# Hybrid recurrent, Fourier and convolution block with a 32-expert mixture

A Trainium2 kernel in Tile, and a series of changes to it. Each change is traced through the code, then its result is given.

One large SBUF tile `B` is cut by word offsets into 18 weight slots and many smaller regions that are reused as the work moves on; eight PSUM banks hold all matrix products. `sp` streams the weights, `pe` multiplies and transposes, `dve` and `act` do most of the elementwise work, and `pool` fills, broadcasts and starts some loads. Modulation vectors come from `gemv_a` and `gemv`, whose result rows in `bank[7]` are added to bias rows kept in `BMR`. A loop over the experts then gathers rows, applies gate, up and down projections and scatters them back into `Y`, and the last step normalises `Y` and multiplies it by `FGB`. Under `tc.manual_schedule()` the code's own order counts, and tracked reads and writes of the shared words supply the waits.

## The inputs

The reference program's inputs, by name, type and shape:

~~~text
x: float32 [1, 256, 1024]
c: float32 [1, 1024]
ctx: float32 [1, 256, 1024]
c_ctx: float32 [1024]
w_mod: float32 [1, 1024, 6144]
b_mod: float32 [1, 6144]
norm1_g: float32 [1, 1024]
norm2_g: float32 [1, 1024]
w_in: float32 [1, 1024, 1536]
b_in: float32 [1, 1536]
conv_a_w: float32 [1, 2, 4, 256]
conv_a_b: float32 [1, 2, 256]
w_rg_r: float32 [1, 2, 4, 64, 64]
b_rg_r: float32 [1, 2, 4, 64]
w_rg_i: float32 [1, 2, 4, 64, 64]
b_rg_i: float32 [1, 2, 4, 64]
rg_lambda: float32 [1, 2, 256]
w_pool: float32 [1, 4, 64, 64]
b_pool: float32 [1, 4, 64]
pool_scale: float32 [1, 256]
w_four: float32 [1, 4, 64, 64]
b_four: float32 [1, 4, 64]
conv_d_w: float32 [1, 31, 256]
conv_d_b: float32 [1, 256]
ln_d_g: float32 [1, 256]
ln_d_b: float32 [1, 256]
w_pw: float32 [1, 256, 256]
b_pw: float32 [1, 256]
w_out: float32 [1, 1024, 1024]
b_out: float32 [1, 1024]
w_router: float32 [1, 1024, 32]
b_router: float32 [1, 32]
w_gu: float32 [1, 32, 1024, 2048]
b_gu: float32 [1, 32, 2048]
w_down: float32 [1, 32, 1024, 1024]
b_down: float32 [1, 32, 1024]
final_norm_g: float32 [1024]
~~~

## The kernel

This version passes the check below. Parts that the changes do not touch are left out, as marked.

~~~python
import numpy as np
import concourse.bass as bass
import concourse.tile as tile
from concourse import mybir
F32 = mybir.dt.float32
BF16 = mybir.dt.bfloat16
I32 = mybir.dt.int32
AF = mybir.ActivationFunctionType
ALU = mybir.AluOpType
ENG = mybir.EngineType
PSUM = bass.MemoryType.PSUM
P = 128
D = 1024
L = 256
KT = D // P
NE = 32
TOPK = 4
EPS = 1e-6
CAP = 64
MORE = 32
SLOT = 2048
NSLOT = 18
NUN = 6
NPAIR = NSLOT // 2
W_OUT = [12, 13, 10, 11]
MODS = [0, 2, 3, 1, 9]
RING = [1, 0, 7, 4, 2, 3, 5, 6, 8]
SHIFT = 4096.0
WINDOWS = (2, 4, 8, 16)
NTAP = 31
_VEC = {}
_n = 0
for _name, _w in (("c", 8), ("cc", 8), ("n1", 8), ("b_in", 12), ("caw", 16), ("cab", 4), ("br", 4), ("bi", 4),
                  ("lam", 4), ("bp", 2), ("ps", 2), ("bf", 2), ("cdw", 62), ("cdb", 2), ("lg", 2), ("lb", 2),
                  ("bpw", 2), ("brt", 32), ("n2", 8), ("bo", 8), ("invw", 2), ("edge", 32), ("n2s", 8)):
    _VEC[_name] = (_n, _n + _w)
    _n += _w
NVEC = _n
M0 = NSLOT * SLOT
O_ID, O_IOTA, O_POSM, O_GATE, O_VEC = M0, M0 + 128, M0 + 384, M0 + 448, M0 + 512
O_FGB, O_G2B, O_H = M0 + 768, M0 + 1792, M0 + 2304
O_XE, O_XET, O_P, O_PG, O_S = M0 + 4352, M0 + 4864, M0 + 5376, M0 + 5888, M0 + 6144
O_GH, O_TH, O_UP, O_AT, O_O = M0 + 6656, M0 + 7168, M0 + 7680, M0 + 8192, M0 + 8704
O_VP, O_VPG, O_VS, O_VO, O_VXT = M0 + 9728, M0 + 9856, M0 + 10112, M0 + 10368, M0 + 11392
O_O2 = M0 + 11904
O_G2D = M0 + 12928
O_CL, O_SL, O_CS, O_ONE, O_BD, O_RC = M0 + 768, M0 + 1280, M0 + 1792, M0 + 2048, M0 + 2176, M0 + 3712
O_U32 = M0 + 4224
O_WPW, O_WRT, O_BM, O_SC = M0 + 4352, M0 + 4864, M0 + 5120, M0 + 7680
O_XA, O_GA, O_XB, O_XC = M0 + 7936, M0 + 8978, M0 + 9490, M0 + 10034
O_V, O_VT, O_ACC, O_TAP, O_PT = M0 + 10546, M0 + 11118, M0 + 11630, M0 + 12142, M0 + 12654
O_LB, O_ACC2 = M0 + 13744, M0 + 13808
O_SM = M0 + 14192
WORDS = M0 + 14448
O_XN, O_POS, O_MATS = M0 + 7936, M0 + 12032, M0 + 13312
O_BR, O_BP = M0 + 2176, M0 + 768
O_RT = M0 + 10546
def tile_hybrid_moe(tc, x, ctx, vec, mats, const, pos_col, pos_row, rows, bias, w_mod, w_in, w_out,
                    w_gu, w_down, out):
    nc = tc.nc
    pe, dve, act, pool, sp = nc.tensor, nc.vector, nc.scalar, nc.gpsimd, nc.sync
    with tc.tile_pool(name="big", bufs=1) as big, tc.tile_pool(name="acc", bufs=1, space=PSUM) as acc_pool, \
            tc.manual_schedule():
        B = big.tile([P, WORDS], F32, name="B")
        T = big.tile([96, 3072], BF16, name="T")
        E3 = big.tile([96, NE], BF16, name="E3")
        UB = big.tile([P, P], BF16, name="UB")
        OB = big.tile([P, P], BF16, name="OB")
        MB = big.tile([P, 2, NE], BF16, name="MB")
        CNT = big.tile([1, NE + 1], I32, name="CNT")
        bank = [acc_pool.tile([P, 512], F32, name=f"bank{i}") for i in range(8)]
        def R(off, n):
            return B[:, off:off + n]
        def slot(i):
            return R(i * SLOT, SLOT)
        ident = R(O_ID, 128)
        VEC = R(O_VEC, NVEC)
        def v(name, i=0, n=1):
            a, _ = _VEC[name]
            return VEC[:, a + i:a + i + n]
        half = lambda b, t: bank[b][:, 256 * t:256 * t + 256]
        cols2 = [slice(512 * q, 512 * q + 512) for q in range(2)]
        X = slot(17).rearrange("p (c d) -> p c d", c=2)
        CTX = slot(16).rearrange("p (c d) -> p c d", c=2)
        XT = slot(16).rearrange("p (k n) -> p k n", k=KT)
        YT = slot(17).rearrange("p (k n) -> p k n", k=KT)
        UT = R(14 * SLOT, 4096).rearrange("p (k n) -> p k n", k=KT)
        W_1 = R(8 * SLOT, 8 * 768).rearrange("p (k n) -> p k n", k=KT)
        W_2 = R(11 * SLOT, 8 * 768).rearrange("p (k n) -> p k n", k=KT)
        BMR = R(O_BM, 2048)
        BMA = BMR[:, 512:1024].rearrange("p (h n) -> p h n", h=2)
        MB_, MC_, RWN = (BMR[:, 512 * i:512 * i + 512] for i in (2, 3, 0))
        pos1, pos2 = R(O_POS, 512), R(O_POS + 512, 512)
        rsel = R(O_POS + 1024, 384).rearrange("p (b n) -> p b n", b=3)
        SC = R(O_SC, 256).rearrange("p (k m) -> p k m", k=KT)
        SM = R(O_SM, 256)
        epsc, onec = SM[:, 0:1], SM[:, 3:4]
        MATS = R(O_MATS, 768)
        BD = R(O_BD, 1536).rearrange("p (i n) -> p i n", i=12)
        ONE = R(O_ONE, 128)
        CS = R(O_CS, 256).rearrange("p (b n) -> p b n", b=2)
        CL = R(O_CL, 512).rearrange("p (c n) -> p c n", c=2)
        SL = R(O_SL, 512).rearrange("p (c n) -> p c n", c=2)
        U32 = R(O_U32, 128)
        WPW = R(O_WPW, 512).rearrange("p (k n) -> p k n", k=2)
        WRT = R(O_WRT, 256).rearrange("p (k n) -> p k n", k=KT)
        BR = R(O_BR, 768)
        BP = R(O_BP, 1152).bitcast(BF16).rearrange("p (j n) -> p j n", j=3)
        G1c, GBc, A2c, SH2c = SM[:, 44:52], SM[:, 52:60], SM[:, 200:208], SM[:, 8:16]
        A2s, SH2s = SM[:, 208:216], SM[:, 216:224]
        dve.memset(pos1[64:128, :], 0.0)
        dve.memset(pos2, 0.0)
        dve.memset(SC, 0.0)
        pool.memset(epsc, EPS)
        pool.memset(onec, 1.0)
        pool.memset(rsel, 0.0)
        for c in range(2):
            for h in range(2):
                r0 = 64 * c + 32 * h
                pool.memset(rsel[r0:r0 + 1, c, 64 * h:64 * h + 64], 1.0)
        pool.memset(BMR, 0.0)
        def load_mod(i):
            if i < KT:
                h, q = divmod(i, 4)
                for kl in range(2):
                    r0 = (2 * q + kl) * P
                    sp.dma_start(slot(i)[:, 1024 * kl:1024 * kl + 1024].rearrange("p (t n) -> p t n", t=2),
                                 w_mod[r0:r0 + P, 0:2048].rearrange("p (t h n) -> p t h n", t=2, h=2)[:, :, h, :])
            else:
                b, k = divmod(i, KT)
                sp.dma_start(slot(MODS[(i - KT) % 5]), w_mod[k * P:(k + 1) * P, b * 2048:(b + 1) * 2048])
        def load_in1(k):
            sp.dma_start(W_1[:, k, 0:256], w_in[k * P:(k + 1) * P, 0:256])
            sp.dma_start(W_1[:, k, 256:768], w_in[k * P:(k + 1) * P, 1024:1536])
        def load_in2(k):
            sp.dma_start(W_2[:, k, :], w_in[k * P:(k + 1) * P, 256:1024])
        sp.dma_start(ident, const[:, 0:128])
        sp.dma_start(VEC, vec)
        sp.dma_start(pos1[0:64, :], pos_col)
        for g in range(4):
            sp.dma_start(pos2[32 * g:32 * g + 1, :], pos_row[g:g + 1, :])
        sp.dma_start(BR, bias)
        sp.dma_start(CTX, ctx.rearrange("(c p) d -> p c d", p=P))
        sp.dma_start(X, x.rearrange("(c p) d -> p c d", p=P))
        for i in range(4):
            load_mod(i)
        for g in range(4):
            pool.dma_start(BMR[32 * g:32 * g + 1, :], rows[g:g + 1, :])
            pool.dma_start(BMR[32 * g + 1:32 * g + 2, 512:1024], rows[g:g + 1, 512:1024])
        for k in range(4):
            load_in1(k)
        sp.dma_start(U32, const[:, 128:256])
        for i in range(4, 8):
            load_mod(i)
        for k in range(4, 8):
            load_in1(k)
        t16 = SM[:, 16:32]
        sp_a, sp_b, sp_c, sp_d = (SM[:, 176 + 4 * i:180 + 4 * i] for i in range(4))
        act.activation(t16, v("c", 0, 16), AF.Tanh, scale=0.5)
        act.activation(sp_a, v("lam", 0, 4), AF.Abs)
        act.activation(sp_a, sp_a, AF.Exp, scale=-1.0)
        act.activation(SM[:, 1:2], epsc, AF.Sqrt)
        for h in range(2):
            dve.tensor_copy(rsel[0:64, 2, 64 * h:64 * h + 64], ident[0:64, 0:64])
        dve.scalar_tensor_tensor(t16, t16, 1.0, v("c", 0, 16), op0=ALU.add, op1=ALU.mult)
        for s in range(2):
            dve.tensor_scalar(SC[:, :, s], t16[:, 8 * s:8 * s + 8], 0.5, None, op0=ALU.mult)
        def rsqrt_newton(y, w, t):
            act.activation(y, w, AF.Sqrt)
            dve.reciprocal(y, y)
            dve.tensor_tensor(out=t, in0=y, in1=y, op=ALU.mult)
            dve.tensor_tensor(out=t, in0=t, in1=w, op=ALU.mult)
            dve.tensor_scalar(t, t, -0.5, 1.5, op0=ALU.mult, op1=ALU.add)
            dve.tensor_tensor(out=y, in0=y, in1=t, op=ALU.mult)
        pe.matmul(bank[0], rsel[:, 2, :], pos1, start=True, stop=True)
        for c in range(2):
            pe.matmul(bank[1 + c], rsel[:, c, :], pos2, start=True, stop=True)
        ss, rs, tn = SM[:, 32:36], SM[:, 36:40], SM[:, 40:44]
        XNS = [R(O_XN + 1024 * i, 1024) for i in range(4)]
        pair = lambda t, s: t[:, 2 * s:2 * s + 2]
        def norm1_sq(s, src):
            for c in range(2):
                act.activation(XNS[2 * s + c], src[:, c, :], AF.Square, accum_out=ss[:, 2 * s + c:2 * s + c + 1])
        def norm1(s, src):
            dve.tensor_scalar(pair(ss, s), pair(ss, s), 1.0 / D, EPS, op0=ALU.mult, op1=ALU.add)
            rsqrt_newton(pair(rs, s), pair(ss, s), pair(tn, s))
            act.activation(XNS[2 * s + 1], src[:, 1, :], AF.Copy, scale=rs[:, 2 * s + 1:2 * s + 2])
            dve.tensor_scalar(XNS[2 * s], src[:, 0, :], rs[:, 2 * s:2 * s + 1], None, op0=ALU.mult)
        def transposes(s, k2):
            ps = bank[3 + k2]
            for dk in range(2):
                k = 2 * k2 + dk
                for c in range(2):
                    pe.transpose(ps[:, dk * 256 + c * P:dk * 256 + (c + 1) * P],
                                 XNS[2 * s + c][:, k * P:(k + 1) * P], ident)
        def turned(s, k2, eng):
            dst, src = UT[:, 2 * k2:2 * k2 + 2, (1 - s) * 256:(2 - s) * 256], bank[3 + k2].rearrange("p (k n) -> p k n", k=2)
            if eng is act:
                act.activation(dst, src, AF.Copy)
            else:
                dve.tensor_copy(dst, src)
        def turned_x(k):
            dve.tensor_scalar(UT[:, k, 256:512], half(3 + k // 2, k % 2), A1c[:, k:k + 1], S1c[:, k:k + 1],
                              op0=ALU.mult, op1=ALU.add)
        def raw(k2):
            ps = bank[4 + k2 % 2]
            for dk in range(2):
                k = 2 * k2 + dk
                for c in range(2):
                    pe.transpose(ps[:, dk * 256 + c * P:dk * 256 + (c + 1) * P], X[:, c, k * P:(k + 1) * P], ident)
        def raw_keep(k2):
            ps = bank[4 + k2 % 2]
            act.activation(XT[:, 2 * k2:2 * k2 + 2, :], ps.rearrange("p (k n) -> p k n", k=2), AF.Copy)
        A1c, S1c = SM[:, 208:224], SM[:, 224:240]
        A1v = A1c.rearrange("p (s h q j) -> p s h j q", s=2, h=2, q=2)
        S1v = S1c.rearrange("p (s h q j) -> p s h j q", s=2, h=2, q=2)
        N1v = v("n1", 0, 8).rearrange("p (h q j) -> p h j q", h=2, q=2)
        def gemv_a(i):
            w = slot(i)
            for kl in range(2):
                k = 2 * (i % 4) + kl
                for g in range(4):
                    pe.matmul(bank[7][32 * g:32 * g + 32, 0:256], SC[:, k, :], w[:, kl * 1024 + g * 256:kl * 1024 + g * 256 + 256],
                              start=(k == 0), stop=(k == KT - 1))
        def mod_rows(h):
            dve.tensor_tensor(out=BMA[:, h, :], in0=bank[7][:, 0:256], in1=BMA[:, h, :], op=ALU.add)
        def mod_turn(h, tb):
            for j in range(2):
                pe.transpose(tb[:, j * P:(j + 1) * P], BMA[:, h, j * P:(j + 1) * P], ident)
        def mod_cols(h, tb):
            tc_ = tb[:, 0:256].rearrange("p (j g s) -> p j g s", j=2, g=4)
            for s in range(2):
                dve.scalar_tensor_tensor(A1v[:, s, h], tc_[:, :, 2:4, s], 1.0, N1v[:, h], op0=ALU.add, op1=ALU.mult)
                dve.tensor_copy(S1v[:, s, h], tc_[:, :, 0:2, s])
        def modulate(k, s, eng):
            dst = UT[:, k, (1 - s) * 256:(2 - s) * 256]
            a, b = A1c[:, 8 * s + k:8 * s + k + 1], S1c[:, 8 * s + k:8 * s + k + 1]
            if eng is act:
                act.activation(dst, dst, AF.Identity, scale=a, bias=b)
            else:
                eng.tensor_scalar(dst, dst, a, b, op0=ALU.mult, op1=ALU.add)
        def gemv(i):
            b, k = divmod(i, KT)
            w = slot(MODS[(i - KT) % 5])
            for g in range(4):
                pe.matmul(bank[7][32 * g:32 * g + 32, :], SC[:, k, :], w[:, g * 512:(g + 1) * 512],
                          start=(k == 0), stop=(k == KT - 1))
            if i + 5 < 24:
                load_mod(i + 5)
        def load_out(q):
            sp.dma_start(slot(W_OUT[q]).rearrange("p (k n) -> p k n", k=2),
                         w_out[256 * q:256 * q + 256, :].rearrange("(k p) n -> p k n", p=P))
        def w_out_k(k):
            return slot(W_OUT[k // 2])[:, (k % 2) * 1024:(k % 2) * 1024 + 1024]
        iota = R(O_IOTA, 256)
        dve.memset(OB, 1.0)
        for j in range(3):
            dve.tensor_copy(BP[:, j, :], BR)
            if j < 2:
                dve.tensor_tensor(out=BR, in0=BR, in1=BP[:, j, :], op=ALU.subtract)
        E32 = SM[:, 64:96]
        for q in range(4):
            dve.tensor_copy(E32[32 * q:32 * q + 32, :], ident[0:32, 0:32])
        dve.tensor_copy(E3, E32[0:96, :])
        for j in range(3):
            for b in range(4):
                pool.dma_start(T[32 * j:32 * j + 32, 768 * b:768 * b + 768], BP[32 * b:32 * b + 32, j, :])
        norm1_sq(1, CTX)
        norm1(1, CTX)
        for c in range(2):
            dve.tensor_tensor(out=X[:, c, 0:512], in0=X[:, c, 0:512], in1=bank[1 + c], op=ALU.add)
            dve.tensor_tensor(out=X[:, c, 512:1024], in0=X[:, c, 512:1024], in1=bank[0], op=ALU.add)
        for k2 in range(4):
            transposes(1, k2)
        norm1_sq(0, X)
        turned(1, 0, dve)
        turned(1, 1, dve)
        norm1(0, X)
        turned(1, 2, act)
        turned(1, 3, act)
        for i in range(4):
            gemv_a(i)
        mod_rows(0)
        for k2 in range(2):
            transposes(0, k2)
        mod_turn(0, bank[0])
        mod_cols(0, bank[0])
        for k2 in range(2, 4):
            transposes(0, k2)
        for k in range(4):
            turned_x(k)
            modulate(k, 1, pool if k % 2 else act)
        turned(0, 2, act)
        turned(0, 3, dve)
        raw(0)
        raw(1)
        raw_keep(0)
        raw_keep(1)
        dve.tensor_copy(UB, U32)
        sp.dma_start(MATS, mats[:, 0:768])
        for k in range(8):
            load_in2(k)
        sp.dma_start(CS, const[:, 768:1024].rearrange("p (b n) -> p b n", b=2))
        sp.dma_start(CL[:, 0, :], const[:, 256:512])
        sp.dma_start(SL[:, 0, :], const[:, 512:768])
        sp.dma_start(WPW, mats[:, 768:1280].rearrange("p (k n) -> p k n", k=2))
# ... lines 307 to 309 left out
        XA_, DD = (0, 1), (8, 9, 10, 11)
# ... lines 311 to 324 left out
        def tiles(ns, ks):
            for k in ks:
                for n in ns:
                    proj(n, k)
# ... lines 329 to 372 left out
        MV = MATS.rearrange("p (i n) -> p i n", i=12)
        for h in range(2):
            dve.tensor_copy(BD[64 * h:64 * h + 64, :, 64 * h:64 * h + 64], MV[64 * h:64 * h + 64, :, :])
        XA = R(O_XA, 1042).rearrange("p (t n) -> p t n", t=2)
# ... lines 377 to 379 left out
        V = R(O_V, 572).rearrange("p (t n) -> p t n", t=2)
        XB = R(O_XB, 544).rearrange("p (t n) -> p t n", t=2)
# ... lines 382 to 388 left out
        def bin_(n):
            return v("b_in", n, 1)
        def xa_view(t):
            return XA[:, t, 3:521].rearrange("p (s l) -> p s l", s=2)[:, :, 0:256]
        def two(ap):
            return ap.rearrange("p (s l) -> p s l", s=2)
        VT = R(O_VT, 512).rearrange("p (t n) -> p t n", t=2)
# ... lines 396 to 412 left out
        def lru_gates(i):
            d, t = order[i]
            n = 2 * d + t
            for q in range(2):
                pe.matmul(bank[2 * (i % 2) + q], BD[:, 4 * q + n, :], sets[i][0], start=True, stop=True)
        def lru_tanh(i):
            d, t = order[i]
            n = 2 * d + t
            for q in range(2):
                act.activation(sets[i][1 + q], bank[2 * (i % 2) + q], AF.Tanh, scale=0.5, bias=brh[:, 4 * q + n:4 * q + n + 1])
            act.activation(sets[i][3], sets[i][1], AF.Tanh, scale=sp2[:, n:n + 1], bias=sp2[:, n:n + 1])
            act.activation(sets[i][1], sets[i][1], AF.Exp, scale=sp4n[:, n:n + 1], bias=sp4n[:, n:n + 1])
        def lru_mid(i):
            xc, r, ig, a = sets[i]
            dve.scalar_tensor_tensor(a, r, 1.0, a, op0=ALU.add, op1=ALU.mult)
            dve.scalar_tensor_tensor(ig, ig, 1.0, xc, op0=ALU.add, op1=ALU.mult)
            dve.scalar_tensor_tensor(r, a, -2.0, a, op0=ALU.add, op1=ALU.mult)
            act.activation(a, a, AF.Copy, scale=-1.0, bias=1.0)
        def lru_sqrt(i):
            act.activation(sets[i][1], sets[i][1], AF.Sqrt, scale=-0.25)
        def lru_scan(i):
            xc, r, ig, a = sets[i]
            d, _ = order[i]
            dve.tensor_tensor(out=ig, in0=r, in1=ig, op=ALU.mult)
            if d == 0:
                dve.tensor_tensor_scan(xc, a, ig, 0.0, op0=ALU.mult, op1=ALU.add)
            else:
                dve.tensor_tensor_scan(xc[:, ::-1], a[:, ::-1], ig[:, ::-1], 0.0, op0=ALU.mult, op1=ALU.add)
        ACC = R(O_ACC, 512).rearrange("p (t n) -> p t n", t=2)
# ... lines 442 to 456 left out
        def taps_sum():
            for t in range(2):
                dve.tensor_tensor(out=sums[t, 0], in0=sums[t, 0], in1=sums[t, 1], op=ALU.add)
        GA, XC = R(O_GA, 512), R(O_XC, 512)
        Z = R(8 * SLOT, 1024).rearrange("p (c t n) -> p c t n", c=2, t=2)
        GU = R(8 * SLOT + 1024, 512)
        RC = R(O_RC, 512).rearrange("p (t n) -> p t n", t=2)
        VC, SQ, SI = R(O_VT, 512), R(O_XC, 512), R(O_TAP, 512)
        hlf = lambda ap, t: ap[:, 256 * t:256 * t + 256]
        def out_mm(k, first=False):
            for i in range(KT):
                pe.matmul(half(i // 2, i % 2), w_out_k(k)[:, i * P:(i + 1) * P], YT[:, k, :],
                          start=(first and i % 2 == 0), stop=False)
# ... lines 470 to 498 left out
        def load_to(n):
            while nxt[0] < min(n, NE * NUN):
                e, u = stream[nxt[0]]
                load_unit(nxt[0], e, u, e == NE - 1)
                nxt[0] += 1
        ln_b = (5, 4)
        def ln_mean(t):
            pe.matmul(half(ln_b[t], 0), ONE, ACC[:, t, :], start=True, stop=True)
            dve.tensor_tensor(out=hlf(VC, t), in0=ACC[:, t, :], in1=half(ln_b[t], 0), op=ALU.subtract)
            act.activation(hlf(SQ, t), hlf(VC, t), AF.Square)
        def ln_var(t):
            pe.matmul(half(ln_b[t], 0), ONE, hlf(SQ, t), start=True, stop=True)
            act.activation(hlf(SQ, t), half(ln_b[t], 0), AF.Sqrt, bias=epsc)
        def ln_scale(t):
            dve.tensor_tensor(out=hlf(VC, t), in0=hlf(VC, t), in1=hlf(SQ, t), op=ALU.mult)
            dve.tensor_scalar(hlf(VC, t), hlf(VC, t), lgh[:, t:t + 1], lgh[:, 2 + t:3 + t], op0=ALU.mult, op1=ALU.add)
        def gemvs(*ks):
            for i in ks:
                gemv(i)
# ... lines 518 to 560 left out
        gemvs(13, 14, 15)
        dve.tensor_tensor(out=MB_, in0=bank[7], in1=MB_, op=ALU.add)
        for t in range(2):
            for q, M in enumerate((CL, SL)):
# ... lines 565 to 575 left out
        PT = R(O_PT, 1088).rearrange("p (b n) -> p b n", b=4)
# ... lines 577 to 613 left out
        for j in range(4):
            pe.transpose(bank[4][:, j * P:(j + 1) * P], MB_[:, j * P:(j + 1) * P], ident)
        out_mm(4, first=True)
        act.activation(SI, VC, AF.Tanh)
# ... lines 618 to 651 left out
        for t in range(2):
            hf, hb_ = sets[2 * t][0][:, 256:512], sets[2 * t + 1][0][:, 0:256]
            dve.tensor_tensor(out=hf, in0=hf, in1=hb_, op=ALU.add)
            dve.scalar_tensor_tensor(YT[:, t, :], hf, 0.5, GA[:, 256 * t:256 * t + 256], op0=ALU.mult, op1=ALU.mult)
        dve.tensor_tensor(out=MC_, in0=bank[7], in1=MC_, op=ALU.add)
        out_mm(6)
        for j in range(4):
            pe.transpose(bank[7][:, j * P:(j + 1) * P], MC_[:, j * P:(j + 1) * P], ident)
        LB = R(O_LB, 32)
        for k in range(KT):
# ... lines 662 to 674 left out
        H = R(O_H, 2048).rearrange("p (c d) -> p c d", c=2)
        N = [[bank[4 + 2 * c + q] for q in range(2)] for c in range(2)]
        Y = [[bank[2], bank[3]], [bank[6], bank[7]]]
        rt = R(O_RT, 572)
        LT = rt[:, 0:256]
        LG = rt[:, 256:320].rearrange("p (c e) -> p c e", c=2)
        M8 = rt[:, 320:336].rearrange("p (c e) -> p c e", c=2)
        MK = rt[:, 336:400].rearrange("p (c e) -> p c e", c=2)
        EX = rt[:, 400:464].rearrange("p (c e) -> p c e", c=2)
        nm, sm, rsm = rt[:, 464:466], rt[:, 466:468], rt[:, 468:470]
        jk = R(O_ACC, 512)
        GT = R(O_GATE, 64).rearrange("p (c e) -> p c e", c=2)
        PM = R(O_POSM, 64).rearrange("p (c e) -> p c e", c=2)
        LR = bank[1][:, 0:64].rearrange("p (c e) -> p c e", c=2)
        CN = bank[1][:, 128:160]
        pos = bank[1][:, 256:320].rearrange("p (c e) -> p c e", c=2)
        def finish(b):
            for i in (2 * b, 2 * b + 1):
                for k in range(2):
                    pe.matmul(half(b, i % 2), w_out_k(k)[:, i * P:(i + 1) * P], YT[:, k, :],
                              start=False, stop=(k == 1 and i % 2 == 1))
            for i in (2 * b, 2 * b + 1):
                dve.scalar_tensor_tensor(XT[:, i, :], half(b, i % 2), G1c[:, i:i + 1], XT[:, i, :],
                                         op0=ALU.mult, op1=ALU.add)
        def natural(i):
            for c in range(2):
                pe.transpose(N[c][i // 4][:, (i % 4) * P:(i % 4 + 1) * P], XT[:, i, c * P:(c + 1) * P], ident)
        def seed(c):
            for i in range(KT):
                pe.matmul(Y[c][i // 4][:, (i % 4) * P:(i % 4 + 1) * P], XT[:, i, c * P:(c + 1) * P], ident,
                          start=(i % 4 == 0), stop=False)
        def logits(k):
            g = k % 4
            pe.matmul(bank[0][32 * g:32 * g + 32, 0:256], WRT[:, k, :], XT[:, k, :], start=(k < 4), stop=(k >= 4))
        def squares(b, q, a, z):
            for c in range(2):
                act.activation(jk[:, a:z], N[c][q][:, a:z], AF.Square, scale=D ** -0.5, accum_out=ssq[:, b, c:c + 1])
# ... lines 712 to 751 left out
        def gates(c):
            dve.tensor_tensor_reduce(out=EX[:, c, :], in0=EX[:, c, :], in1=MK[:, c, :], op0=ALU.mult, op1=ALU.add,
                                     scale=1.0, scalar=0.0, accum_out=sm[:, c:c + 1])
            dve.reciprocal(rsm[:, c:c + 1], sm[:, c:c + 1])
            dve.tensor_scalar(GT[:, c, :], EX[:, c, :], rsm[:, c:c + 1], None, op0=ALU.mult)
# ... lines 757 to 762 left out
        FGB, G2B = R(O_FGB, 1024), R(O_G2B, 512)
        pool.partition_broadcast(G2B, MC_[96:97, :])
        pool.partition_broadcast(G2B[0:64, :], MC_[64:65, :])
        for q in range(2):
            pool.partition_broadcast(FGB[:, 512 * q:512 * q + 512], RWN[64 + 32 * q:65 + 32 * q, :])
        G2D = R(O_G2D, 512).rearrange("p (q n) -> p q n", q=2)
        for q in range(2):
            row = MC_[64 + 32 * q:65 + 32 * q, :]
            pool.partition_broadcast(G2D[:, q, :], row[:, 256:512])
            pool.partition_broadcast(G2D[0:64, q, :], row[:, 0:256])
        XE = R(O_XE, 512)
        XET = R(O_XET, 512).rearrange("p (j n) -> p j n", j=4)
        VXT = R(O_VXT, 256).rearrange("p (j n) -> p j n", j=2)
        PP = [R(O_P + 256 * i, 256).rearrange("p (c e s) -> p c e s", c=2, e=2) for i in range(2)]
        PGf = R(O_PG, 256)
        SS = [R(O_S + 256 * i, 256) for i in range(2)]
        GH, TH, UP = R(O_GH, 512), R(O_TH, 512), R(O_UP, 512)
        AT = R(O_AT, 512).rearrange("p (j n) -> p j n", j=4)
        OP = [R(O_O, 1024), R(O_O2, 1024)]
        VP = R(O_VP, 64).rearrange("p (c s) -> p c s", c=2)
        VAT = R(O_AT, 256).rearrange("p (j n) -> p j n", j=4)
        VPG = R(O_VPG, 256).rearrange("p (c s) -> p c s", c=2)
        VS, VO = R(O_VS, 256), R(O_VO, 1024)
# ... lines 786 to 788 left out
        def one_hot(pr):
            p = PP[pr % 2]
            e0 = 2 * pr
            dve.tensor_tensor(out=p, in0=iota[:, 0:CAP].unsqueeze(1).unsqueeze(1).to_broadcast([P, 2, 2, CAP]),
                              in1=PM[:, :, e0:e0 + 2].unsqueeze(3).to_broadcast([P, 2, 2, CAP]), op=ALU.is_equal)
        def gated(pr):
            p = PP[pr % 2]
            e0 = 2 * pr
            dve.tensor_tensor(out=PGf.rearrange("p (c e s) -> p c e s", c=2, e=2), in0=p,
                              in1=GT[:, :, e0:e0 + 2].unsqueeze(3).to_broadcast([P, 2, 2, CAP]), op=ALU.mult)
        def s_pair(pg, dst, ps):
            for c in range(2):
                pe.transpose(ps[:, c * P:(c + 1) * P], pg[:, c * P:(c + 1) * P], ident)
            act.activation(dst, ps[:, 0:256], AF.Copy)
        def pick(p):
            for c in range(2):
                for g in range(2):
                    pe.matmul(mis[0][64 * g:64 * g + 64, :], p[:, c, :], H[:, c, 512 * g:512 * g + 512],
                              start=(c == 0), stop=(c == 1))
        def picked():
            act.activation(XE, mis[0], AF.Copy)
# ... lines 810 to 817 left out
        def strided():
            for i, rows_ in enumerate((MC_[0:64, :], MB_[64:128, :])):
                for j in range(4):
                    a = 256 * (j // 2)
                    pe.transpose((G1, G0)[i][:, 64 * j:64 * j + 64],
                                 rows_[:, a:a + 256].rearrange("p (n k) -> p k n", k=2)[:, j % 2, :],
                                 ident[64 * i:64 * i + 64, 64 * i:64 * i + 64])
        def strided_cols():
            ta, ts = (b[:, 0:256].rearrange("p (j g m) -> p j g m", j=4, g=2) for b in (G1, G0))
            dve.scalar_tensor_tensor(jg(A2s), ta[:, :, :, 0], 1.0, jg(v("n2s", 0, 8)), op0=ALU.add, op1=ALU.mult)
            dve.tensor_copy(jg(SH2s), ts[:, :, :, 0])
        def bias_mm(dst, e, col, g):
            pe.matmul(dst[64 * g:64 * g + 64, :], E3[:, e:e + 1].to_broadcast([96, CAP]), T[:, col:col + 512],
                      start=True, stop=False)
# ... lines 832 to 841 left out
        def swiglu():
            dve.tensor_scalar(GH, G0, 7.0, 0.5, op0=ALU.min, op1=ALU.mult)
            act.activation(TH, GH, AF.Tanh, scale=1.702)
            dve.tensor_scalar(UP, G1, 7.0, -7.0, op0=ALU.min, op1=ALU.max)
            dve.scalar_tensor_tensor(UP, UP, 1.0, GH, op0=ALU.add, op1=ALU.mult)
            dve.scalar_tensor_tensor(UP, TH, 1.0, UP, op0=ALU.add, op1=ALU.mult)
        def act_cols(e, j):
            if by_halves[e]:
                return UP[:, j * P:(j + 1) * P]
            return UP.rearrange("p (n k) -> p k n", k=4)[:, j, :]
        def turn_act(e, at):
            for j in range(4):
                pe.transpose(mis[0][:, j * P:(j + 1) * P], act_cols(e, j), ident)
            act.activation(at, mis[0].rearrange("p (j n) -> p j n", j=4), AF.Copy)
        def down(e, dst):
            for g in range(2):
                bias_mm(dst, e, 2048 + g * 512, g)
            for k in range(KT):
                for g in range(2):
                    pe.matmul(dst[64 * g:64 * g + 64, :], AT[:, k % 4, (k // 4) * 64:(k // 4) * 64 + 64],
                              dn[e, k, g], start=False, stop=(k == KT - 1))
# ... lines 863 to 873 left out
        def keep_half(q):
            for g in range(2):
                a = 512 * q + 256 * g
                dve.tensor_tensor(out=OP[1][64:128, a:a + 256], in0=mis[1 - q][64 * g:64 * g + 64, 0:256],
                                  in1=G2D[64 * g:64 * g + 64, q, :], op=ALU.mult)
        def keep(dst, p0, ps):
            for g in range(2):
                dve.tensor_tensor(out=dst[p0:p0 + 64, 512 * g:512 * g + 512], in0=ps[64 * g:64 * g + 64, :],
                                  in1=G2B[64 * g:64 * g + 64, :], op=ALU.mult)
        def scatter_part(s, o, c, q, a=0, b=512, last=False):
            pe.matmul(Y[c][q][:, a:b], s[:, c * P:(c + 1) * P], o[:, 512 * q + a:512 * q + b], start=False, stop=last)
        def scatter(s, o):
            for c in range(2):
                for q in range(2):
                    scatter_part(s, o, c, q)
# ... lines 889 to 940 left out
        dve.tensor_copy(CNT[:, 0:NE], CN[0:1, :])
        dve.tensor_reduce(out=cm, in_=CN[0:1, :], op=ALU.max, axis=mybir.AxisListType.X)
        c30 = CN[0:1, :][:, NE - 2:NE - 1]
        dve.tensor_scalar(cm, c30, float(MORE), cm, op0=ALU.add, op1=ALU.max)
# ... lines 945 to 949 left out
        turn_rows(XET, mis[1])
        seed(1)
        pool.memset(VPG, 0.0)
        pool.memset(VO, 0.0)
        load_to(NPAIR)
        parts = [(0, 0), (0, 1), (1, 0), (1, 1)]
        for e in range(NE - 1):
            pr, par = divmod(e, 2)
            if e < NE - 2:
                r = nc.values_load(CNT[0:1, e:e + 1], min_val=0, max_val=L, engines=engines)
            if e > 0:
                down(e - 1, mis[1])
                load_to(e * NUN + NPAIR)
            if e < NE - 2:
                with tc.If(r > CAP):
                    block(e, CAP)
            if e > 0:
                keep(OP[(e - 1) // 2 % 2], 64 * ((e - 1) % 2), mis[1])
            mine = parts if e == NE - 2 else parts[3:] if par else parts[:3]
            adds = [lambda c=c, q=q: scatter_part(SS[(pr - 1) % 2], OP[(pr - 1) % 2], c, q) for c, q in mine]
            adds = adds if pr > 0 else []
            gate_up(e, XET)
            if e == NE - 2:
                load_to(NE * NUN)
            pick(PP[(e + 1) // 2 % 2][:, :, (e + 1) % 2, :])
            swiglu()
            picked()
            for f in adds[:1]:
                f()
            turn_rows(XET, mis[1])
            turn_act(e, AT)
            for f in adds[1:]:
                f()
            if par == 1:
                s_pair(PGf, SS[(pr + 1) % 2], G1)
            elif e == 0:
                gated(0)
                s_pair(PGf, SS[0], G1)
            if par == 0 and e + 2 < NE:
                one_hot(pr + 1)
                gated(pr + 1)
        e = NE - 1
        r = nc.values_load(CNT[0:1, e:e + 1], min_val=0, max_val=L, engines=engines)
        gate_up(e, XET)
        swiglu()
        down(e - 1, mis[1])
        turn_act(e, AT2)
        with tc.If(r > CAP):
            block(e, CAP)
        keep(OP[1], 0, mis[1])
        down_half(e, 0, range(KT))
        keep_half(0)
        down_half(e, 1, range(4))
        scatter_part(SS[1], OP[1], 0, 0, 0, 480)
        scatter_part(SS[1], OP[1], 1, 0, 0, 480)
        down_half(e, 1, range(4, KT))
        keep_half(1)
        more = engines + [ENG.SP]
        r = nc.values_load(CNT[0:1, NE:NE + 1], min_val=0, max_val=L + MORE, engines=more)
        with tc.If(r > CAP + MORE):
            for e in range(NE):
                base = CAP if e == NE - 2 else CAP + MORE
                r = nc.values_load(CNT[0:1, e:e + 1], min_val=0, max_val=L, engines=more)
                with tc.If(r > base):
                    for u in range(NUN):
                        load_unit(u, e, u)
                    block(e, base)
                    for b in range(base + MORE, L, MORE):
                        with tc.If(r > b):
                            block(e, b)
        for c in range(2):
            scatter_part(SS[1], OP[1], c, 0, 480, 512, last=True)
        for c in range(2):
            scatter_part(SS[1], OP[1], c, 1, last=True)
        fin = R(O_H, 2048).rearrange("p (c d) -> p c d", c=2)
        jk = R(O_XE, 1024)
        ss3, rs3, tn3 = R(O_XE + 1024, 4), R(O_XE + 1028, 4), R(O_XE + 1032, 4)
        act.activation(SM[:, 1:2], epsc, AF.Sqrt)
        def squares(c, q):
            act.activation(jk[:, cols2[q]], Y[c][q], AF.Square, scale=D ** -0.5, accum_out=ss3[:, 2 * c + q:2 * c + q + 1])
        def weigh(c, q):
            dve.tensor_tensor(out=fin[:, c, cols2[q]], in0=Y[c][q], in1=FGB[:, cols2[q]], op=ALU.mult)
        def mean(c):
            dve.tensor_scalar(ss3[:, 2 * c:2 * c + 1], ss3[:, 2 * c:2 * c + 1], ss3[:, 2 * c + 1:2 * c + 2], EPS,
                              op0=ALU.add, op1=ALU.add)
            act.activation(rs3[:, c:c + 1], ss3[:, 2 * c:2 * c + 1], AF.Sqrt)
        def newton(c):
            w_, r_, t_ = ss3[:, 2 * c:2 * c + 1], rs3[:, c:c + 1], tn3[:, c:c + 1]
            dve.reciprocal(r_, r_)
            dve.scalar_tensor_tensor(t_, r_, w_, r_, op0=ALU.mult, op1=ALU.mult)
            dve.tensor_scalar(t_, t_, -0.5, 1.5, op0=ALU.mult, op1=ALU.add)
            return r_, t_
        for c in range(2):
            squares(c, 0)
            weigh(c, 0)
        squares(0, 1)
        mean(0)
        weigh(0, 1)
        squares(1, 1)
        r_, t_ = newton(0)
        mean(1)
        dve.tensor_scalar(fin[:, 0, :], fin[:, 0, :], r_, t_, op0=ALU.mult, op1=ALU.mult)
        sp.dma_start(out[0:P, :], fin[:, 0, :])
        r_, t_ = newton(1)
        dve.tensor_tensor(out=r_, in0=r_, in1=t_, op=ALU.mult)
        dve.scalar_tensor_tensor(fin[:, 1, cols2[1]], Y[1][1], r_, FGB[:, cols2[1]], op0=ALU.mult, op1=ALU.mult)
        act.activation(fin[:, 1, cols2[0]], fin[:, 1, cols2[0]], AF.Copy, scale=r_)
        sp.dma_start(out[P:2 * P, :], fin[:, 1, :])
def _constants():
    f = np.float32
    q = D // 4
    omega = (f(1.0) / (f(10000.0) ** (np.arange(q, dtype=f) / f(q)))).astype(f)
    def emb(p):
        ang = (p.astype(f)[:, None] * omega[None, :]).astype(f)
        return np.concatenate([np.sin(ang), np.cos(ang)], axis=-1).astype(f)
    pos_col, pos_row = emb(np.arange(64)), emb(np.arange(4))
    t = np.arange(L)
    ang = 2 * np.pi * ((t[:128, None] * t[None, :]) % L) / L
    cl, sl = np.cos(ang), np.sin(ang)
    h = np.arange(64)
    ang = 2 * np.pi * ((h[:, None] * h[None, :]) % 64) / 64
    cs = np.zeros((2, 128, 128))
    for i in range(2):
        cs[0, 64 * i:64 * i + 64, 64 * i:64 * i + 64] = np.cos(ang) / 128
        cs[1, 64 * i:64 * i + 64, 64 * i:64 * i + 64] = -np.sin(ang) / 128
    upper = np.triu(np.ones((128, 128)), 1)
    const = np.concatenate([np.eye(128), upper, cl, sl, cs[0], cs[1]], axis=1).astype(f)
    invw, edge = np.zeros((128, 2)), np.zeros((128, 2, 2, 8))
    for g, w in enumerate(WINDOWS):
        lo, hi = np.clip(t - w // 2, 0, L), np.clip(t + w - w // 2, 0, L)
        fac = w / (hi - lo)
        rows = slice(64 * (g % 2), 64 * (g % 2) + 64)
        invw[rows, g // 2] = 1.0 / w
        edge[rows, g // 2, 0] = fac[:8]
        edge[rows, g // 2, 1] = fac[-8:]
    return pos_col, pos_row, const, np.concatenate([invw, edge.reshape(128, 32)], axis=1).astype(f)
def _layout(i):
    def cols(a, n=None):
        return a.reshape(-1, 128).transpose(1, 0)
    pos_col, pos_row, const, vconst = _constants()
    vec = np.concatenate([
        cols(i["c"][0]), cols(i["c_ctx"]), cols(i["norm1_g"][0]), cols(i["b_in"][0]),
        cols(i["conv_a_w"][0]), cols(i["conv_a_b"][0]), cols(i["b_rg_r"][0]), cols(i["b_rg_i"][0]),
        cols(i["rg_lambda"][0]), cols(i["b_pool"][0]), cols(i["pool_scale"][0]), cols(i["b_four"][0]),
        cols(i["conv_d_w"][0]), cols(i["conv_d_b"][0]), cols(i["ln_d_g"][0]), cols(i["ln_d_b"][0]),
        cols(i["b_pw"][0]), np.broadcast_to(i["b_router"][0][None, :], (128, NE)),
        cols(i["norm2_g"][0]), cols(i["b_out"][0]), vconst,
        i["norm2_g"][0].reshape(4, 128, 2).transpose(1, 0, 2).reshape(128, 8)], axis=1)
    def blocks(a):
        return a.reshape(-1, 2, 64, 64).transpose(1, 2, 0, 3).reshape(128, -1)
    mats = np.concatenate([
        blocks(i["w_rg_r"][0]), blocks(i["w_rg_i"][0]), blocks(i["w_pool"][0]), blocks(i["w_four"][0]),
        i["w_pw"][0].reshape(2, 128, 256).transpose(1, 0, 2).reshape(128, 512),
        i["w_router"][0].reshape(8, 128, NE).transpose(1, 0, 2).reshape(128, 256)], axis=1)
    fg = np.concatenate([np.zeros((2, 512), np.float32), i["final_norm_g"].reshape(2, 512)], axis=0)
    bm = i["b_mod"][0].reshape(3, 4, 512)
    ba = i["b_mod"][0][0:2048].reshape(2, 2, 2, 256).transpose(0, 2, 1, 3).reshape(4, 512)
    rows = np.concatenate([fg, ba, bm[1], bm[2]], axis=1)
    bias = np.concatenate([i["b_gu"][0], i["b_down"][0]], axis=1).reshape(NE, 4, 768).transpose(1, 0, 2).reshape(128, 768)
    return {
        "x": i["x"][0], "ctx": i["ctx"][0], "vec": vec, "mats": mats, "const": const,
        "pos_col": pos_col, "pos_row": pos_row, "rows": rows, "bias": bias,
        "w_mod": i["w_mod"][0], "w_in": i["w_in"][0], "w_out": i["w_out"][0],
        "w_gu": i["w_gu"][0], "w_down": i["w_down"][0],
    }
def kernel(**inputs):
    import concourse.bacc as _bacc
    from concourse.bass_utils import run_bass_kernel_spmd as _run
    nc = _bacc.Bacc("TRN2", target_bir_lowering=False, num_devices=1)
    given = {name: np.asarray(a) for name, a in inputs.items()}
    arrays, args = {}, []
    for name, a in _layout(given).items():
        a = np.ascontiguousarray(a)
        arrays[f"in_{name}_dram"] = a
        args.append(nc.dram_tensor(f"in_{name}_dram", a.shape, mybir.dt.from_np(a.dtype), kind="ExternalInput").ap())
    args.append(nc.dram_tensor("out_0_dram", (L, D), F32, kind="ExternalOutput").ap())
    with tile.TileContext(nc) as tc:
        tile_hybrid_moe(tc, *args)
    r = _run(nc, [arrays], core_ids=[0])
    return r.results[0]["out_0_dram"].reshape(1, L, D)
~~~

## The check

Each version is built for the chip and then run in the instruction-level simulator with its race detector on. The run must end, and the outputs must be finite and agree with the reference within bounds. A version can fail by a data race (a PSUM bank conflict among them), a semaphore race, a deadlock, NaN or inf, wrong values, a read of memory that it has not written, or a refusal by the build. The simulator fills memory that was never written with NaN and refuses most reads of bytes that still belong to an earlier tile. Tile gives a tile its slot at its first write; tiles of one tag take their slots in the order in which the code first writes them, while other ready work may be reordered; a deadlock over slots is found when the kernel is built.

## Change 1, to the kernel above

~~~diff
--- before.py
+++ after.py
@@ -88,8 +88,8 @@
         W_1 = R(8 * SLOT, 8 * 768).rearrange("p (k n) -> p k n", k=KT)
         W_2 = R(11 * SLOT, 8 * 768).rearrange("p (k n) -> p k n", k=KT)
         BMR = R(O_BM, 2048)
-        BMA = BMR[:, 512:1024].rearrange("p (h n) -> p h n", h=2)
-        MB_, MC_, RWN = (BMR[:, 512 * i:512 * i + 512] for i in (2, 3, 0))
+        BMA = BMR[:, 0:512].rearrange("p (h n) -> p h n", h=2)
+        MB_, MC_, RWN = (BMR[:, 512 * i:512 * i + 512] for i in range(1, 4))
         pos1, pos2 = R(O_POS, 512), R(O_POS + 512, 512)
         rsel = R(O_POS + 1024, 384).rearrange("p (b n) -> p b n", b=3)
         SC = R(O_SC, 256).rearrange("p (k m) -> p k m", k=KT)
@@ -146,7 +146,7 @@
             load_mod(i)
         for g in range(4):
             pool.dma_start(BMR[32 * g:32 * g + 1, :], rows[g:g + 1, :])
-            pool.dma_start(BMR[32 * g + 1:32 * g + 2, 512:1024], rows[g:g + 1, 512:1024])
+            pool.dma_start(BMR[32 * g + 1:32 * g + 2, 0:512], rows[g:g + 1, 0:512])
         for k in range(4):
             load_in1(k)
         sp.dma_start(U32, const[:, 128:256])
@@ -1104,7 +1104,7 @@
     fg = np.concatenate([np.zeros((2, 512), np.float32), i["final_norm_g"].reshape(2, 512)], axis=0)
     bm = i["b_mod"][0].reshape(3, 4, 512)
     ba = i["b_mod"][0][0:2048].reshape(2, 2, 2, 256).transpose(0, 2, 1, 3).reshape(4, 512)
-    rows = np.concatenate([fg, ba, bm[1], bm[2]], axis=1)
+    rows = np.concatenate([ba, bm[1], bm[2], fg], axis=1)
     bias = np.concatenate([i["b_gu"][0], i["b_down"][0]], axis=1).reshape(NE, 4, 768).transpose(1, 0, 2).reshape(128, 768)
     return {
         "x": i["x"][0], "ctx": i["ctx"][0], "vec": vec, "mats": mats, "const": const,
~~~

The change moves the `ba` block to the front of `rows` and `fg` to the end, and shifts `BMA`, `MB_`, `MC_`, `RWN` and the second `BMR` load to match. Two things are to be checked: whether each `BMR` slice and load names the columns where `_layout` puts its block, and whether `MB_`, `MC_` and `RWN` are last read before `PP`, `PGf`, `SS` and `GH` overwrite them.

`_layout` now builds `rows` as `[ba, bm[1], bm[2], fg]`, each block 512 columns wide. The load into `BMR[32 * g:32 * g + 1, :]` copies all 2048 columns, so `ba` starts at 0, `bm[1]` at 512, `bm[2]` at 1024 and `fg` at 1536. `BMA` is `BMR[:, 0:512]`, and `range(1, 4)` gives `MB_`, `MC_` and `RWN` the next three starts. The second load brings columns 0 to 511 to partitions `32 * g + 1`, so `BMA` gets `ba` there too. Each name meets its block.

`O_BM` is M0 + 5120. `MB_` therefore covers `PP[1]` and `PGf` (M0 + 5632 to 6143), `MC_` covers `SS` and `RWN` covers `GH`. The `partition_broadcast` reads of `MC_` and `RWN` stand above the expert loop. `strided` reads `MC_` and `MB_` in one call; the sound starting kernel has `MC_` under `GH`, so that call precedes expert 0's `swiglu`. In that iteration `swiglu` writes `GH`, and `s_pair(PGf, SS[0], G1)`, `gated(0)` and `one_hot(pr + 1)` all follow it. The old contents have been used by then. `BMA` now lies under `XET` and `PP[0]`, which hold the routed rows and their one-hot selection; `mod_turn` reads `BMA` to make `A1c` and `S1c`, on which the routing itself depends, so those reads come first.

Verdict: it passes the check.

Result: the version passed the check.

## Change 2, to the kernel above

~~~diff
--- before.py
+++ after.py
@@ -88,8 +88,8 @@
         W_1 = R(8 * SLOT, 8 * 768).rearrange("p (k n) -> p k n", k=KT)
         W_2 = R(11 * SLOT, 8 * 768).rearrange("p (k n) -> p k n", k=KT)
         BMR = R(O_BM, 2048)
-        BMA = BMR[:, 512:1024].rearrange("p (h n) -> p h n", h=2)
-        MB_, MC_, RWN = (BMR[:, 512 * i:512 * i + 512] for i in (2, 3, 0))
+        BMA = BMR[:, 0:512].rearrange("p (h n) -> p h n", h=2)
+        MB_, MC_, RWN = (BMR[:, 512 * i:512 * i + 512] for i in range(1, 4))
         pos1, pos2 = R(O_POS, 512), R(O_POS + 512, 512)
         rsel = R(O_POS + 1024, 384).rearrange("p (b n) -> p b n", b=3)
         SC = R(O_SC, 256).rearrange("p (k m) -> p k m", k=KT)
~~~

The change makes `BMA` the first 512 columns of `BMR` and `MB_`, `MC_` and `RWN` the next three blocks, leaving the loads and `_layout` alone. Two things are to be checked: whether each of the four slices names the block that `rows` places there, and whether partitions `32 * g + 1` of `BMA` receive the bias that `mod_rows` adds.

`_layout` concatenates `[fg, ba, bm[1], bm[2]]`, and `BMR[32 * g:32 * g + 1, :]` receives row `g` whole. Columns 0 to 511 are `fg`, 512 to 1023 `ba`, 1024 to 1535 `bm[1]` and 1536 to 2047 `bm[2]`. The new slices start `BMA` at 0, `MB_` at 512, `MC_` at 1024 and `RWN` at 1536, so all four name a wrong block. `FGB` is broadcast from partitions 64 and 96 of `RWN`, which are rows 2 and 3 of `bm[2]`: `FGB` holds elements 5120 to 6143 of `b_mod[0]`, not `final_norm_g`.

The second load still writes `ba` to columns 512 to 1023 of partitions `32 * g + 1`, which now belong to `MB_`. In `BMA` those partitions keep the zeros of `pool.memset(BMR, 0.0)`, so `mod_rows` adds no bias for the context; on partitions 64 and 96 it adds `final_norm_g` to scale rows.

That second fault runs earlier, but the last multiplication covers it: `weigh` and the closing `scalar_tensor_tensor` scale every output element by `FGB`, a modulation bias.

Verdict: it gives wrong values.

Result: the version gave wrong values.

~~~text
output 0 (1, 256, 1024): relative error 1.000e+00 (under 2e-2 is asked for); farthest at (0, 22, 86): -0.26883265376091003 for -95.31924438476562
~~~

## Change 3, to the kernel above

~~~diff
--- before.py
+++ after.py
@@ -23,7 +23,7 @@
 NUN = 6
 NPAIR = NSLOT // 2
 W_OUT = [12, 13, 10, 11]
-MODS = [0, 2, 3, 1, 9]
+MODS = [0, 2, 3, 9, 1]
 RING = [1, 0, 7, 4, 2, 3, 5, 6, 8]
 SHIFT = 4096.0
 WINDOWS = (2, 4, 8, 16)
@@ -146,7 +146,7 @@
             load_mod(i)
         for g in range(4):
             pool.dma_start(BMR[32 * g:32 * g + 1, :], rows[g:g + 1, :])
-            pool.dma_start(BMR[32 * g + 1:32 * g + 2, 512:1024], rows[g:g + 1, 512:1024])
+            pool.dma_start(BMR[32 * g + 1:32 * g + 2, 0:512], rows[g:g + 1, 0:512])
         for k in range(4):
             load_in1(k)
         sp.dma_start(U32, const[:, 128:256])
@@ -1104,7 +1104,7 @@
     fg = np.concatenate([np.zeros((2, 512), np.float32), i["final_norm_g"].reshape(2, 512)], axis=0)
     bm = i["b_mod"][0].reshape(3, 4, 512)
     ba = i["b_mod"][0][0:2048].reshape(2, 2, 2, 256).transpose(0, 2, 1, 3).reshape(4, 512)
-    rows = np.concatenate([fg, ba, bm[1], bm[2]], axis=1)
+    rows = np.concatenate([ba, bm[1], bm[2], fg], axis=1)
     bias = np.concatenate([i["b_gu"][0], i["b_down"][0]], axis=1).reshape(NE, 4, 768).transpose(1, 0, 2).reshape(128, 768)
     return {
         "x": i["x"][0], "ctx": i["ctx"][0], "vec": vec, "mats": mats, "const": const,
~~~

The change swaps the last two `MODS` entries, puts `ba` first and `fg` last in `rows`, and moves the second `BMR` load to columns 0 to 511. Two things are to be checked: whether every read of `W_1` in `slot(9)` precedes `load_mod(11)`, and whether the `BMA`, `MB_`, `MC_` and `RWN` slices name the blocks that `rows` now holds there.

`slot(9)` is words 2048 to 4095 of `W_1`, where 768 words belong to each `k`: the end of `k` = 2, all of 3 and 4, and the start of 5. With `MODS[3]` at 9, `load_mod(11)` writes those words. Its order against `proj` does not settle the outcome, because the final factor below is wrong whichever weights `proj` reads.

`rows` is now `[ba, bm[1], bm[2], fg]`, while the slices keep `BMA` at column 512, `MB_` at 1024, `MC_` at 1536 and `RWN` at 0. `BMA` thus holds `bm[1]`, `MB_` holds `bm[2]`, `MC_` holds `fg` and `RWN` holds `ba`. The second load puts `ba` into columns 0 to 511 of partitions `32 * g + 1`, which is `RWN`, so the same partitions of `BMA` keep zeros.

`FGB` is broadcast from partitions 64 and 96 of `RWN`, rows 2 and 3 of `ba`. `weigh` and the closing `scalar_tensor_tensor` then multiply every element of `Y` by a scale bias from `b_mod`, and `final_norm_g` never reaches the output as its factor.

Verdict: it gives wrong values.

Result: the version gave wrong values.

~~~text
output 0 (1, 256, 1024): relative error 1.000e+00 (under 2e-2 is asked for); farthest at (0, 22, 86): 0.019845012575387955 for -95.31924438476562
~~~
